# A change to a kernel

A Trainium2 kernel in raw Bass. Each change is traced through the code before it is run; then its result is given, and at the end why.

## The inputs

From the reference program:

~~~python
D_MODEL = 1024
BATCH = 1
SEQ = 128
DEPTH = 2
DEC_BATCH = 1
DEC_SEQ = 512
PAST_LEN = 128
GRID_W = 64
MIX_W = D_MODEL
N_HEADS = 4
QK_DIM = 64
V_DIM = 2 * QK_DIM
ATTN_W = N_HEADS * V_DIM
F_GROUPS = 4
F_CH = (MIX_W - ATTN_W) // F_GROUPS
FOURIER_W = F_GROUPS * F_CH
QK_W = N_HEADS * 2 * QK_DIM
IN_W = 2 * QK_W + ATTN_W + FOURIER_W
ROPE_THETA = 10000.0
Q_BLOCK = 128
D_FF = 2816
N_EXPERTS = 8
TOP_K = 2
D_FF_E = 1024
N_DENSE = (DEPTH + 1) // 2
N_MOE = DEPTH // 2
N_MOD = 6
EPS = 1e-6
kernel_name = "hybrid_diffattn_fnet_prefix_dit_step"
_drawn_inputs = setup_inputs
def setup_inputs(seed: int = 0) -> dict:
    key = jax.random.key(seed)
    ks = jax.random.split(key, 24)
    D = D_MODEL
    def nrm(k, shape, s):
        return jax.random.normal(k, shape, jnp.float32) * s
    return {
        "x_prompt": nrm(ks[0], (BATCH, SEQ, D), 1.0),
        "x_sample": nrm(ks[1], (DEC_BATCH, DEC_SEQ, D), 1.0),
        "cache_k": nrm(ks[2], (DEC_BATCH, DEPTH, PAST_LEN, N_HEADS, 2, QK_DIM), 1.0),
        "cache_v": nrm(ks[3], (DEC_BATCH, DEPTH, PAST_LEN, N_HEADS, V_DIM), 1.0),
        "c": nrm(ks[4], (DEC_BATCH, D), 1.0),
        "c_ctx": nrm(ks[5], (D,), 1.0),
        "g_attn_pre": 1.0 + nrm(ks[6], (DEPTH, D), 0.05),
        "g_attn_post": 1.0 + nrm(ks[7], (DEPTH, D), 0.05),
        "g_ffn_pre": 1.0 + nrm(ks[8], (DEPTH, D), 0.05),
        "g_ffn_post": 1.0 + nrm(ks[9], (DEPTH, D), 0.05),
        "w_ada": nrm(ks[10], (DEPTH, D, N_MOD * D), 0.5 * D ** -0.5),
        "b_ada": nrm(ks[11], (DEPTH, N_MOD * D), 0.01),
        "w_in": nrm(ks[12], (DEPTH, D, IN_W), D ** -0.5),
        "lam_params": nrm(ks[13], (DEPTH, 4, QK_DIM), 0.1),
        "g_subln": 1.0 + nrm(ks[14], (DEPTH, V_DIM), 0.05),
        "w_fnet": nrm(ks[15], (DEPTH, F_GROUPS, F_CH, F_CH), F_CH ** -0.5),
        "w_out": nrm(ks[16], (DEPTH, MIX_W, D), MIX_W ** -0.5),
        "w_gate": nrm(ks[17], (N_DENSE, D, D_FF), D ** -0.5),
        "w_up": nrm(ks[18], (N_DENSE, D, D_FF), D ** -0.5),
        "w_down": nrm(ks[19], (N_DENSE, D_FF, D), D_FF ** -0.5),
        "w_router": nrm(ks[20], (N_MOE, D, N_EXPERTS), D ** -0.5),
        "e_gate": nrm(ks[21], (N_MOE, N_EXPERTS, D, D_FF_E), D ** -0.5),
        "e_up": nrm(ks[22], (N_MOE, N_EXPERTS, D, D_FF_E), D ** -0.5),
        "e_down": nrm(ks[23], (N_MOE, N_EXPERTS, D_FF_E, D), D_FF_E ** -0.5),
    }
def setup_inputs(seed=0):
    import zlib
    import numpy as np
    out = dict(_drawn_inputs(seed))
    spreads = {}
    factors = {}
    for name, (base, spread) in spreads.items():
        noise = np.random.default_rng([zlib.crc32(name.encode()), seed]).standard_normal(out[name].shape)
        drawn = base * np.exp(spread * noise) if base else spread * noise
        out[name] = __import__('jax').numpy.asarray(drawn.astype(out[name].dtype))
    for name, factor in factors.items():
        out[name] = (out[name] * factor).astype(out[name].dtype)
    return out
~~~

## The kernel

This version passes the check below. Parts that the changes do not touch are left out, as marked.

~~~python
import math
from contextlib import ExitStack
import numpy as np
import concourse.bass as bass
from concourse import mybir
from concourse.alu_op_type import AluOpType as ALU
F32 = mybir.dt.float32
F32R = mybir.dt.float32r
U32 = mybir.dt.uint32
I32 = mybir.dt.int32
ACT = mybir.ActivationFunctionType
AX = mybir.AxisListType
D = 1024
KC = D // 128
L = 2
T_LAT, T_CTX, PAST = 512, 128, 128
T = T_LAT + T_CTX
NT = T // 128
H, QK, V = 4, 64, 128
G = 4
F_DENSE, F_EXP, E = 2816, 1024, 8
UNIT = 2048
RING = 3
FIRST = 8
# ... lines 25 to 36 left out
BANK = 512
# ... lines 38 to 57 left out
def stat_no(l, kind, t=0):
    if kind == "pre_a" and l == 0:
        return t + 1
    if kind == "sub":
        return l * 21 + 6
    base = {"post_a": 6 + 21 * l, "pre_f": 6 + 21 * l, "post_f": 16 + 21 * l, "pre_a": 16}[kind]
    if kind == "post_f" and l == L - 1:
        return base + t + 1
    if kind[:4] == "post":
        return base + max(2 * t - 1, 0) + 1
    return base + min(2 * t + 2, 2 * NT - 1) + 1
def stat_col(l, kind, t=0):
    return l * 40 + {"pre_a": 0, "sub": 20, "post_a": 5, "pre_f": 10, "post_f": 15}[kind] + t
# ... lines 71 to 76 left out
        self.i, self.per, self.at = i, per, list(self.total)
# ... lines 78 to 85 left out
        before, k = self.total[b], self.per.get(b, 0) if self.i is not None else 0
# ... lines 87 to 89 left out
def build(nc, dram, out):
# ... lines 91 to 93 left out
    with ExitStack() as ctx:
        def sem(name):
            return ctx.enter_context(nc.semaphore(name))
        top = [(nc.sbuf_base + 31) // 32 * 32]
        def at(name, shape, dt, offset):
            return nc.alloc_sbuf_tensor_at(name, shape, dt, offset=offset)
# ... lines 100 to 109 left out
        act_off = top[0]
        hn_h = sb("hn_h", [128, KC, T], F32R)
        hn_l = sb("hn_l", [128, KC, T], F32R)
        half_kc = KC // 2 * T * 4
        mx_h = at("mx_h", [128, KC, T], F32R, act_off)
        mx_l = at("mx_l", [128, KC, T], F32R, act_off + 2 * half_kc)
        junk = at("junk", [128, NT, D], F32, act_off)
        o_all = at("o_all", [128, NT, H * V], F32, act_off + half_kc)
        probs = at("probs", [128, 2, 2, T], F32, act_off + 3 * half_kc)
        o_sq = at("o_sq", [128, NT, H * V], F32, act_off + 3 * half_kc)
        eacc = at("eacc", [128, NT, D], F32, act_off)
        xg = at("xg", [128, KC, 2, SLOTS], F32R, act_off + 20480)
        y_l = [at("y_l0", [128, D], F32R, act_off + 36864), at("y_l1", [128, D], F32R, x_off + 14336)]
# ... lines 123 to 125 left out
        m_off = top[0]
        top[0] += 51200
        fT = at("fT", [128, G, T], F32, m_off)
        qT = at("qT", [128, H, T], F32, m_off + 10240)
        kT = at("kT", [128, H, T + PAST], F32, m_off + 20480)
        vt = at("vt", [128, NT + 1, H * V], F32, m_off + 32768)
        rope_t = at("rope_t", [128, T_LAT], F32, m_off + 45056)
# ... lines 133 to 139 stand in the diff
        hid_l = at("hid_l", [128, 2, T], F32R, m_off + 10240)
        acc = at("acc", [128, NT, D], F32, m_off + 25600)
        z = at("z", [128, NT, D], F32, m_off + 25600)
        ht_h = at("ht_h", [128, NT, D], F32R, m_off)
        ht_l = at("ht_l", [128, NT, D], F32R, m_off + 20480)
        junk2 = at("junk2", [128, NT, D], F32, m_off)
        pick = at("pick", [128, NT, SLOTS], F32R, m_off + 40960)
        pickT = at("pickT", [128, 2, T], F32R, m_off + 46080)
        gate_off = top[0]
        gate_bc = sb("gate_bc", [128, 2, D])
        w_fn = at("w_fn", [128, G * 128], F32, gate_off)
        m12 = at("m12", [128, G, 2, 128], F32, gate_off + 2048)
# ... lines 152 to 154 left out
        ident, rot, c128, s128 = (consts[:, 128 * i:128 * (i + 1)] for i in range(4))
# ... lines 156 to 169 left out
        ssq = sb("ssq", [128, L * 40])
        msq = sb("msq", [128, L * 40])
        rstd = sb("rstd", [128, L * 40])
# ... lines 173 to 177 left out
        gsub = sb("gsub", [128, L])
# ... lines 179 to 215 left out
        ps = ctx.enter_context(nc.psum_tensor("ps", [128, 8 * BANK], F32))
        def bank(b, lo, hi):
            return ps[:, b * BANK + lo:b * BANK + hi]
# ... lines 219 to 224 left out
        bank_full = [sem(f"bank_full{b}") for b in range(8)]
        bank_free = [sem(f"bank_free{b}") for b in range(8)]
        params_landed, x_landed = sem("params_landed"), sem("x_landed")
# ... lines 228 to 233 left out
        ssq_ready, rstd_ready = sem("ssq_ready"), sem("rstd_ready")
# ... lines 235 to 239 left out
        o_ready = sem("o_ready")
        sub_v_ready, sub_h_ready, mxa_ready = sem("sub_v_ready"), sem("sub_h_ready"), sem("mxa_ready")
        m12_ready = sem("m12_ready")
        zh_ready, zl_ready = sem("zh_ready"), sem("zl_ready")
# ... lines 244 to 260 left out
        fills = Fills()
# ... lines 262 to 269 left out
        def _(pe):
            mm = nc.tensor.matmul
            def fill(key, b):
                before = fills.next(key, b)
                if not (isinstance(before, int) and before == 0):
                    pe.wait_ge(bank_free[b], before)
            def all_read():
                for b in range(8):
                    if fills.total[b]:
                        pe.wait_ge(bank_free[b], fills.total[b])
# ... lines 280 to 350 left out
            def proj_in(l):
# ... lines 352 to 367 left out
                for u in range(6, 8):
                    n = unit_no["in", l, u]
                    pe.wait_ge(wl_ready, n + 1)
                    for t in range(NT):
# ... lines 372 to 378 left out
                        last.then_inc(bank_full[b], 1)
                all_read()
            def attention(l):
# ... lines 382 to 386 left out
                def turn_probs(s):
# ... lines 388 to 393 left out
                    last.then_inc(bank_full[4], 1)
                def values(s):
# ... lines 396 to 402 left out
                    last.then_inc(bank_full[6], 1)
                for s, (h, t) in enumerate(steps):
                    pe.wait_ge(rope_ready, 2 * H * l + 2 * h + 2)
# ... lines 406 to 415 left out
                    last.then_inc(bank_full[0], 1)
# ... lines 417 to 426 left out
                    if s and ADA_STEPS[l][t] == 0:
                        values(s - 1)
                if turn is not None:
                    ada_turn(turn)
                turn_probs(len(steps) - 1)
# ... lines 432 to 441 stand in the diff
                        b = 2 + (2 * t + g2) % 6
                        fill(("z", l, t, g2), b)
                        for g in (2 * g2, 2 * g2 + 1):
# ... lines 445 to 461 stand in the diff
                    for g in range(G):
# ... lines 463 to 468 stand in the diff
                                          start=(i == 0 and t == 0 and j == 0), stop=(i == 1 and t == 3 and j == 2),
                                          skip_group_check=True)
                        if i == 1:
# ... lines 472 to 477 stand in the diff
                        for j, (zz, w) in enumerate(((z_h, dft_h), (z_h, dft_l), (z_l, dft_h))):
# ... lines 479 to 485 stand in the diff
                    for hf in range(2):
                        b = 4 + 2 * cond + hf
                        fill(("gate_bc", g, cond, hf), b)
                        for c in range(4):
                            last = mm(bank(b, c * 128, (c + 1) * 128), gcol[:, 4 * hf + c, cond:cond + 1].broadcast_to([128, 128]),
                                      ident, start=True, stop=True)
# ... lines 492 to 509 stand in the diff
                            if kh == 1:
                                last.then_inc(bank_full[b], 1)
                            elif t == NT - 1:
                                last.then_inc(sums_used, 1)
            def hidden(l, key, n0, i, slots, k):
                for part, name in enumerate(("gate", "up")):
# ... lines 516 to 518 left out
                    for j in range(2):
                        b = 2 * j
                        fill((key, name, j), b)
                        three([bank(b, 0, HALF), bank(b + 1, 0, HALF)],
                              lambda w, kk, j=j: w[:, kk * COLS + j * 128:kk * COLS + j * 128 + 128],
                              [(0, HALF), (HALF, T)], slots[part], range(KC)).then_inc(bank_full[b], 1)
            def down(l, key, n, i, slot, k):
                pe.wait_ge(wl_ready, n + 1 + i * k)
                pe.wait_ge(hid_ready, 2 + (i * 2 if k else 2 * (N_BLK - 1)))
                for t in range(NT):
                    for hf in range(2):
# ... lines 530 to 537 left out
                        last.then_inc(bank_full[b], 1)
# ... lines 539 to 550 left out
            def gather(key, chunks):
                for c in chunks:
# ... lines 553 to 558 left out
                    last.then_inc(bank_full[b], 1)
            def experts():
# ... lines 561 to 585 left out
                def turn(i, tiles):
                    pe.wait_ge(xg_act, 4 + i * 4)
                    pe.wait_ge(xg_dve, 4 + i * 4)
                    for j, (kind, q) in enumerate(EXP_UNITS):
# ... lines 590 to 622 left out
                        if j == 1:
                            for st, b in ((0, 2), (1, 3)):
# ... lines 625 to 628 left out
                                last.then_inc(bank_full[b], 1)
# ... lines 630 to 633 left out
                            last.then_inc(bank_full[4], 1)
# ... lines 635 to 639 left out
                            last.then_inc(bank_full[5], 1)
# ... lines 641 to 646 left out
                    for r in range(2 * NT):
# ... lines 648 to 654 left out
                        last.then_inc(bank_full[r % 4], 1)
                pe.wait_ge(trips_ready, 1)
                trips = pe.value_load(trips_i[0:1, 0:1], min_val=E, max_val=ROUNDS * E)
                with pe.Fori(0, trips) as i:
# ... lines 659 to 663 left out
                    with pe.Else():
                        fills.total = list(before)
                        turn(i, 1)
                    fills.leave(1)
            pe.wait_ge(params_landed, 80)
            pe.wait_ge(pool_const, 2)
            fill(("lam",), 0)
            pe.wait_ge(lam_v, 1)
            mm(bank(0, 0, 2 * L), ones[0:64, :], lam2[:, :, :].rearrange("p l a -> p (l a)"),
               start=True, stop=True).then_inc(bank_full[0], 1)
            pe.wait_ge(cond_ready, 1)
            pe.wait_ge(dft_ready, 1)
            for u in range(FIRST):
                ada(u, 6 + u % 2)
                if u:
                    ada_turn(u - 1, 5)
            ada_turn(FIRST - 1, 5)
# ... lines 681 to 686 stand in the diff
                first = first_products(unit_no["gate", 0, 0], [(("first", 0), "gate", j) for j in range(2)])
                turn_norm(l, "pre_f", first if l == 0 else router_products)
                (dense, experts)[l]()
        def full(eng, key, i=0, back=0):
            b, first, k = fills.named[key]
            first -= back * k
            eng.wait_ge(bank_full[b], first + i * k if k else first)
# ... lines 694 to 710 left out
        def free(ins, key):
            ins.then_inc(bank_free[fills.named[key][0]], 1)
        @block.sync
        def _(sp):
            sp.dma_start(consts[:, :], dram["consts"]).then_inc(params_landed, 16)
            sp.dma_start(vcol[:, :, :], dram["vcol"]).then_inc(params_landed, 16)
            sp.dma_start(lamt[:, :, :], dram["lam"]).then_inc(params_landed, 16)
            sp.dma_start(w_rt[:, :, :], dram["w_router"]).then_inc(params_landed, 16)
            sp.dma_start(w_fn[:, :], dram["w_fnet"][0]).then_inc(params_landed, 16)
            def unit(n, i=0, k=0, slot=None):
# ... lines 721 to 725 left out
                src = dram["stream"][n] if not k else dram["stream"][bass.ds(n + i * k, 1)].rearrange("a p n -> p (a n)")
                sp.dma_start(raw[s][:, :], src).then_inc(raw_landed[s], 16)
            def expert(e, turn):
                for j in range(N_EU):
                    m = N_STATIC + j
# ... lines 731 to 737 stand in the diff
            for l in range(L):
                first = unit_no["in", l, 0]
                while n < first + RING + 1:
                    unit(n)
                    n += 1
                multiplied(sp, first)
                sp.dma_start(kT[:, :, T_LAT:T], dram["cache_k"][l]).then_inc(cache_landed, 16)
                sp.dma_start(vt[:, NT, :], dram["cache_v"][l]).then_inc(cache_landed, 16)
                ready = unit_no["in", l, 7] + 1
                while n < ready + RING:
                    unit(n)
                    n += 1
                sp.wait_ge(k_out, H * (l + 1))
                sp.wait_ge(v_out, 2 * NT * (l + 1))
                sp.dma_start(out["new_k"][l], kT[:, :, T:T + T_CTX]).then_inc(stored, 16)
                sp.dma_start(out["new_v"][l], vt[:, 4, :]).then_inc(stored, 16)
                if l == 1:
                    sp.wait_ge(x_ready, 2 * NT)
                    sp.dma_start(w_fn[:, :], dram["w_fnet"][1]).then_inc(params_landed, 16)
# ... lines 757 to 790 left out
        def _(pool):
# ... lines 792 to 795 left out
            def split(n, i=0, k=0, count=1):
                s = n % RING
                pool.wait_ge(wh_ready, n + 1 + i * k)
                nc.gpsimd.tensor_tensor(wl[s][:, :], raw[s][:, :], wh[s][:, :].bitcast(F32), ALU.subtract).then_inc(wl_ready, count)
            def rsqrt(l, kind, width, no, count=1):
                c = stat_col(l, kind, no)
                pool.wait_ge(ssq_ready, stat_no(l, kind, no))
                nc.gpsimd.tensor_scalar(msq[:, c:c + count], ssq[:, c:c + count], 1.0 / width, EPS, ALU.mult, ALU.add).then_inc(pool_step, 1)
                steps[0] += 1
                pool.wait_ge(pool_step, steps[0])
                nc.gpsimd.tensor_tensor(rstd[:, c:c + count], msq[:, c:c + count], mhalf[:, 0:count], ALU.pow).then_inc(rstd_ready, 1)
# ... lines 807 to 813 left out
            def upto(n1):
                nonlocal n
                while n < n1:
                    split(n)
                    n += 1
            for l in range(L):
                if l == 0:
# ... lines 821 to 827 stand in the diff
                upto(unit_no["cos", l, 0] + 2)
                rsqrt(l, "sub", V, 0, 20)
                upto(min(unit_no["gate", l, 0] + 1, N_STATIC))
                two_norms((l, "post_a"), (l, "pre_f"))
                if l == 0:
# ... lines 833 to 861 left out
        def _(act):
            chain = [0]
            def split(n, i=0, k=0):
# ... lines 865 to 868 left out
                nc.scalar.copy(wh[s][:, :], raw[s][:, :]).then_inc(wh_ready, 1)
            def square(l, kind, src, t, to):
                c = stat_col(l, kind, t)
                nc.scalar.activation(to[:, t, :], src[:, t, :], ACT.Square, accum_out=ssq[:, c:c + 1]).then_inc(ssq_ready, 1)
            def normalise(l, kind, t):
                act.wait_ge(rstd_ready, stat_no(l, kind, t))
                c = stat_col(l, kind, t)
                nc.scalar.activation(z[:, t, :], x[:, t, :], ACT.Copy, scale=rstd[:, c:c + 1]).then_inc(z_ready, 1)
# ... lines 877 to 914 left out
            nc.scalar.copy(dft_h[:, :], consts[:, 256:512]).then_inc(act_const, 1)
            nc.scalar.copy(rt_h[:, :, :], w_rt[:, :, :]).then_inc(act_const, 1)
# ... lines 917 to 926 left out
            for l in range(L):
                n_in = unit_no["in", l, 0]
                norm_high(l, "pre_a")
                for u in range(6):
                    ahead(n_in + u)
                    for j in range(2):
                        c = 2 * u + j
                        if c < 4:
                            full(act, ("in", l, c))
                            nc.scalar.copy(qT[:, c, :].rearrange("p (a n) -> p a n", a=2), pair(2 * (c % 4))).then_inc(q_out, 1)
                            act.wait_ge(q_out, H * l + c + 1)
                            act.nop().then_inc(bank_free[2 * (c % 4)], 1)
                        if c >= 8:
                            full(act, ("in", l, c))
                            nc.scalar.copy(fT[:, c - 8, :].rearrange("p (a n) -> p a n", a=2), pair(2 * (c % 4))).then_inc(f_out, 1)
                            act.wait_ge(f_out, G * l + c - 8 + 1)
                            act.nop().then_inc(bank_free[2 * (c % 4)], 1)
# ... lines 944 to 946 left out
                def turned(s):
                    full(act, ("aT", l, s))
                    w = T if s % NT < 4 else 128
                    nc.scalar.copy(aT[:, s % 2, 0:w], bank(4, 0, w)).then_inc(aT_ready, 1)
                    act.wait_ge(aT_ready, 20 * l + s + 1)
                    act.nop().then_inc(bank_free[4], 1)
                for s in range(H * NT):
# ... lines 954 to 957 left out
                    for m in range(2):
                        src = pair(2 * m) if t < 4 else bank(2 * m, 0, T_CTX)
                        dst = probs[:, s % 2, m, 0:T].rearrange("p (a n) -> p a n", a=2) if t < 4 else probs[:, s % 2, m, 0:T_CTX]
# ... lines 961 to 965 left out
                    act.nop().then_inc(bank_free[0], 1)
                    for _ in range(ADA_STEPS[l][t]):
                        ahead(nu)
                        nu += 1
                turned(H * NT - 1)
                for t in range(NT):
# ... lines 972 to 987 stand in the diff
                norm_high(l, "pre_f")
                nb = N_BLK
                if l == 1:
                    break
# ... lines 992 to 995 left out
                def high(i, k):
                    for j in range(2):
                        act.wait_ge(hv_ready, j + 1 + (i * 2 + 2 if k else 0))
                        nc.scalar.copy(hid_h[:, j, :], sg[:, j, :]).then_inc(hid_h_ready, 1)
# ... lines 1000 to 1003 left out
                act.nop().then_inc(bank_free[0], 1)
                act.nop().then_inc(bank_free[2], 1)
# ... lines 1006 to 1008 left out
                with act.Fori(0, nb - 1) as i:
# ... lines 1010 to 1014 left out
                    act.nop().then_inc(bank_free[0], 1)
                    act.nop().then_inc(bank_free[2], 1)
# ... lines 1017 to 1028 left out
            def exp_split(j, i):
                m = N_STATIC + j
                act.wait_ge(raw_landed[m % RING], 16 * (m // RING + 1) + i * (16 * N_EU // RING))
                nc.scalar.copy(wh[m % RING][:, :], raw[m % RING][:, :]).then_inc(wh_ready, 1)
            for j in range(RING):
                exp_split(j, 0)
            for t in range(NT):
                for i, ht in enumerate((ht_h, ht_l)):
                    full(act, ("ht", i, t))
                    b = fills.named["ht", i, t][0]
                    nc.scalar.copy(ht[:, t, :], ps[:, b * BANK:b * BANK + D]).then_inc(ht_ready, 1)
                    act.wait_ge(ht_ready, 2 * t + i + 1)
                    act.nop().then_inc(bank_free[b], 1)
# ... lines 1042 to 1095 left out
        def _(dve):
            v = nc.vector
            chain = [0]
            def link(ins):
                chain[0] += 1
                ins.then_inc(dve_step, 1)
                dve.wait_ge(dve_step, chain[0])
# ... lines 1103 to 1108 left out
            def ada_col(l, u):
                full(dve, ("ada_col", l, u))
                b = fills.named["ada_col", l, u][0]
                v.tensor_tensor(modc[:, l, 2 * u:2 * u + 2, :], bank(b, BANK - 4, BANK).rearrange("p (j a) -> p j a", j=2),
                                vcol[:, l, V_BADA + 2 * u:V_BADA + 2 * u + 2].unsqueeze(2).broadcast_to([128, 2, 2]),
                                ALU.add).then_inc(mod_ready, 1)
                dve.wait_ge(mod_ready, 24 * l + u + 1)
                dve.nop().then_inc(bank_free[b], 1)
            def modulation(l, kind):
# ... lines 1118 to 1120 left out
                v.tensor_tensor(mulc[:, m, :, :], mulc[:, m, :, :],
                                vcol[:, l, vg:vg + KC].unsqueeze(2).broadcast_to([128, KC, 2]), ALU.mult).then_inc(mul_ready, 1)
            def norm_low(l, kind):
                m = 2 * l + (kind == "pre_f")
                for c in range(KC):
                    dve.wait_ge(nrm_h_ready, KC * m + c + 1)
                    v.tensor_tensor(hn_l[:, c, :], nrm_v[:, c % 2, :], hn_h[:, c, :].bitcast(F32), ALU.subtract).then_inc(hn_ready, 1)
# ... lines 1128 to 1133 left out
            def attention(l):
                col = None
                todo = [(0, u) for u in range(8, 24)] + [(1, u) for u in range(8)] if l == 0 else [(1, u) for u in range(8, 24)]
                def drain_o(s):
                    h, t = divmod(s, NT)
                    full(dve, ("o", l, s))
                    v.tensor_copy(o_all[:, t, h * V:(h + 1) * V], bank(6, 0, V)).then_inc(o_ready, 1)
                    dve.wait_ge(o_ready, 21 * l + s + 1)
                    dve.nop().then_inc(bank_free[6], 1)
                for s in range(H * NT):
# ... lines 1144 to 1152 left out
                    v.tensor_scalar(nmx[:, :], smx[:, :], -SCALE, None, ALU.mult).then_inc(nmax_ready, 1)
                    dve.wait_ge(exp_ready, 40 * l + 2 * s + 2)
                    link(v.reciprocal(rsum[:, :], ssum[:, :]))
                    link(v.tensor_scalar(rneg[:, :], rsum[:, 1:2], nlam[:, l:l + 1], None, ALU.mult))
                    p0, p1 = probs[:, s % 2, 0, 0:w], probs[:, s % 2, 1, 0:w]
                    link(v.tensor_scalar(p0, p0, rsum[:, 0:1], None, ALU.mult))
                    v.scalar_tensor_tensor(out=p0, in0=p1, scalar=rneg[:, 0:1], in1=p0, op0=ALU.mult, op1=ALU.add).then_inc(a_ready, 1)
# ... lines 1160 to 1164 left out
                        if s and a == 0:
                            drain_o(s - 1)
                    if s and ADA_STEPS[l][t] == 0:
                        drain_o(s - 1)
                assert not todo
# ... lines 1170 to 1189 stand in the diff
                        dve.wait_ge(zh_ready, 10 * l + r + 1)
                        v.tensor_tensor(z_l[:, t, 2 * g2:2 * g2 + 2, :], bank(2 + r % 6, 0, 512).rearrange("p (g e) -> p g e", g=2),
# ... lines 1192 to 1215 stand in the diff
                    dve.wait_ge(mf_ready, 2 * G * l + g + 1)
                    dve.nop().then_inc(bank_free[g], 1)
                dve.wait_ge(mf_h_ready, 5 * l + 5)
                v.tensor_tensor(mx_l[:, 4:8, T_LAT:T], bank(4, 0, 512).rearrange("p (g n) -> p g n", g=4),
# ... lines 1220 to 1225 stand in the diff
                v.tensor_tensor(gcol[:, :, :], modc[:, l, vec * KC:(vec + 1) * KC, :],
                                vcol[:, l, gain:gain + KC].unsqueeze(2).broadcast_to([128, KC, 2]), ALU.mult).then_inc(gcol_ready, 1)
            def gate_rows(g):
                for cond in range(2):
                    for hf in range(2):
                        full(dve, ("gate_bc", g, cond, hf))
                        v.tensor_copy(gate_bc[:, cond, hf * 512:(hf + 1) * 512], bank(4 + 2 * cond + hf, 0, 512)).then_inc(gate_ready, 1)
                dve.wait_ge(gate_ready, 4 * (g + 1))
                for b in range(4, 8):
                    dve.nop().then_inc(bank_free[b], 1)
            def residual(l, kind, t):
                r = 2 * l + (kind == "post_f")
                y = eacc if (l, kind) == (1, "post_f") else acc
                dve.wait_ge(rstd_ready, stat_no(l, kind, t))
                c = stat_col(l, kind, t)
                link(v.scalar_tensor_tensor(out=y[:, t, :], in0=y[:, t, :], scalar=rstd[:, c:c + 1],
# ... lines 1242 to 1244 left out
                v.tensor_tensor(x[:, t, :], x[:, t, :], y[:, t, :], ALU.add).then_inc(x_ready, 1)
            def products(l, key, i, k):
                for j in range(2):
                    full(dve, (key, "up", j), i)
                    view = sg[:, j, :].rearrange("p (a n) -> p a n", a=2)
                    v.tensor_tensor(view, view, pair(2 * j), ALU.mult).then_inc(hv_ready, 1)
                dve.wait_ge(hv_ready, 2 + (i * 2 + 2 if k else 0))
                dve.nop().then_inc(bank_free[0], 1)
                dve.nop().then_inc(bank_free[2], 1)
            def low_hidden(l, i, k):
                for j in range(2):
                    dve.wait_ge(hid_h_ready, j + 1 + (i * 2 + 2 if k else 0))
                    v.tensor_tensor(hid_l[:, j, :], sg[:, j, :], hid_h[:, j, :].bitcast(F32), ALU.subtract).then_inc(hid_ready, 1)
            def add_down(l, key, i, k, rs):
                for r in rs:
# ... lines 1260 to 1262 left out
                    v.tensor_tensor(a, a, bank(4 + r % 4, 0, 512), ALU.add).then_inc(bank_free[4 + r % 4], 1)
            def route():
# ... lines 1265 to 1267 left out
                dve.nop().then_inc(bank_free[0], 1)
                full(dve, ("logits",))
                link(v.tensor_copy(logit[:, :, :].rearrange("p t e -> p (t e)"), bank(0, 0, NT * E)))
                dve.nop().then_inc(bank_free[0], 1)
# ... lines 1272 to 1275 left out
                v.tensor_tensor(gdif[:, :], top8[:, :, 1], top8[:, :, 0], ALU.subtract).then_inc(gexp_ready, 1)
# ... lines 1277 to 1327 left out
            def experts():
# ... lines 1329 to 1333 left out
                with dve.Fori(0, trips) as i:
# ... lines 1335 to 1375 left out
                    for r in range(2 * NT):
# ... lines 1377 to 1379 left out
                        v.tensor_tensor(a, a, bank(r % 4, 0, 512), ALU.add).then_inc(bank_free[r % 4], 1)
                dve.drain().then_inc(y_ready, NT)
            params = 80
            dve.wait_ge(params_landed, params)
            lt = lamt[:, :, :].rearrange("p l (a b) -> p l a b", a=2)
            v.tensor_tensor(lam2[:, :, :], lt[:, :, :, 0], lt[:, :, :, 1], ALU.mult).then_inc(lam_v, 1)
            dve.wait_ge(cond_act, 2)
            v.tensor_tensor(cond_p[:, :, 2:4], cond_s[:, :, :], cond_p[:, :, 0:2].bitcast(F32), ALU.subtract).then_inc(cond_ready, 1)
            dve.wait_ge(act_const, 2)
            v.tensor_tensor(dft_l[:, :], consts[:, 256:512], dft_h[:, :].bitcast(F32), ALU.subtract).then_inc(dft_ready, 1)
            v.tensor_tensor(rt_l[:, :, :], w_rt[:, :, :], rt_h[:, :, :].bitcast(F32), ALU.subtract).then_inc(dft_ready, 1)
# ... lines 1391 to 1396 left out
            def low_first(n):
                dve.wait_ge(wh_ready, n + 1)
                v.tensor_tensor(wl[n % RING][:, :], raw[n % RING][:, :], wh[n % RING][:, :].bitcast(F32), ALU.subtract).then_inc(wl_first, 1)
# ... lines 1400 to 1407 left out
            for l in range(L):
                norm_low(l, "pre_a")
                for c in range(4, 8):
# ... lines 1411 to 1416 left out
                    v.tensor_copy(kT[:, c - 4, T:T + T_CTX], bank(b + 1, T_LAT - HALF, HALF)).then_inc(k_out, 1)
                    dve.wait_ge(k_out, H * l + c - 3)
                    dve.nop().then_inc(bank_free[b], 1)
                for c in range(2 * H):
                    full(dve, ("rot", l, c))
                    a = (qT if c % 2 == 0 else kT)[:, c // 2, 0:T_LAT]
                    link(v.tensor_tensor(rope_t[:, :], bank(c, 0, T_LAT), sin_r, ALU.mult))
                    dve.nop().then_inc(bank_free[c], 1)
                    link(v.tensor_tensor(a, a, cos_r, ALU.mult))
                    v.tensor_tensor(a, a, rope_t[:, :], ALU.add).then_inc(rope_ready, 1)
                    dve.wait_ge(rope_ready, 2 * H * l + c + 1)
                for u in range(2):
                    for t in range(NT):
                        full(dve, ("val", l, u, t))
# ... lines 1431 to 1436 stand in the diff
                def mixed(hf, t):
                    full(dve, ("mix", l, hf, t))
                    b = (5 * hf + t) % 8
                    v.tensor_copy(acc[:, t, hf * 512:(hf + 1) * 512], bank(b, 0, 512)).then_inc(y_ready if hf else dve_step, 1)
                    if hf == 0:
# ... lines 1442 to 1445 left out
                    dve.nop().then_inc(bank_free[b], 1)
# ... lines 1447 to 1449 left out
                gate_column(2 * l + 1)
# ... lines 1451 to 1469 left out
                def summed(t):
                    rs = (2 * t, 2 * t + 1)
                    add_down(l, ("last", l), 0, 0, rs)
                    for r in rs:
                        dve.wait_ge(bank_free[4 + r % 4], fills.named[(("last", l), "down", r)][1])
                    dve.nop().then_inc(y_ready, 1)
# ... lines 1476 to 1506 left out
def kernel(x_prompt, x_sample, cache_k, cache_v, c, c_ctx, g_attn_pre, g_attn_post, g_ffn_pre, g_ffn_post,
# ... lines 1508 to 1511 left out
    A = np.asarray
    consts, cos5, sin5 = shape_constants()
    def wide(w, u):
        return A(w)[:, u * COLS:(u + 1) * COLS].reshape(KC, 128, COLS).transpose(1, 0, 2).reshape(128, UNIT)
    def rows(w, r, n):
        w = A(w)[r:r + n]
        return w.reshape(n // 128, 128, w.shape[1]).transpose(1, 0, 2).reshape(128, UNIT)
    in_cols = [0, 1, 2, 3, 6, 7, 4, 5]
    units = plan_units()
    stream = np.empty((len(units), 128, UNIT), np.float32)
    for n, (kind, l, u) in enumerate(units):
        e, q = divmod(u, EXP_BLK)
        if kind == "ada":
            stream[n] = wide(w_ada[l], u)
        elif kind == "in":
            stream[n] = wide(w_in[l], in_cols[u])
        elif kind == "cos":
            stream[n] = cos5
# ... lines 1530 to 1536 stand in the diff
            stream[n] = wide(w_up[0], u) if l == 0 else wide(e_up[0][e], q)
        else:
            stream[n] = rows(w_down[0], u * COLS, COLS) if l == 0 else rows(e_down[0][e], q * COLS, COLS)
    vrows = np.zeros((L, 128, 128), np.float32)
    for l in range(L):
        parts = [b_ada[l], g_attn_pre[l], g_attn_post[l], g_ffn_pre[l], g_ffn_post[l], c[0], c_ctx, g_subln[l]]
        flat = np.concatenate([A(p).reshape(-1, 128) for p in parts], axis=0)
        vrows[l, :flat.shape[0]] = flat
    x_all = np.concatenate([A(x_sample)[0], A(x_prompt)[0]], axis=0)
    arrays = {
        "stream": stream,
# ... lines 1548 to 1550 left out
        "lam": A(lam_params).transpose(2, 0, 1),
# ... lines 1552 to 1568 left out
~~~

## The check

Each version is built for the chip and then run in the instruction-level simulator with its race detector on. The run must end, and the outputs must be finite and agree with the reference within bounds. A version can fail by a data race, a semaphore race, a deadlock, NaN or inf, wrong values, a read of memory that it has not written, or a refusal by the build. The simulator fills memory that was never written with NaN and refuses most reads of bytes that still belong to an earlier tile. The race detector takes semaphore waits and drains, with what follows from them, as order. Queue order serves between TensorE's matmuls and transposes, except in the row-tile case below; on another engine it does not order a compute instruction's write after an earlier compute instruction's read, whatever the distance. It also counts as data races, when nothing orders them, two engines on one PSUM bank and 32-partition quadrant, reads included; two matmuls from different row tiles of one tiling mode into one bank and quadrant; and two Pool instructions in which different Q7 cores both read or both write the same 16 partitions, the cores being counted from each operand's start partition. A wait on an engine's compute instruction covers its earlier compute instructions. Most reads of SBUF or PSUM bytes last written under another tensor's name are refused, padding included.

## Change 1, to the kernel above

~~~diff
--- before.py
+++ after.py
@@ -133,7 +133,8 @@
         aT = at("aT", [128, 2, T], F32, m_off + 45056)
         z_h = at("z_h", [128, NT, G, 256], F32R, m_off + 10240)
         z_l = at("z_l", [128, NT, G, 256], F32R, m_off + 30720)
-        sub_v = at("sub_v", [128, 2, T], F32, act_off + 3 * half_kc)
+        o_norm = at("o_norm", [128, NT, H * V], F32, m_off)
+        sub_v = at("sub_v", [128, 2, T], F32, m_off + 10240)
         nrm_v = at("nrm_v", [128, 2, T], F32, m_off)
         sg = at("sg", [128, 2, T], F32, m_off)
         hid_h = at("hid_h", [128, 2, T], F32R, m_off + 5120)
@@ -432,10 +433,13 @@
                 values(len(steps) - 1)
                 assert n == unit_no["cos", l, 0], (l, n, unit_no["cos", l, 0])
                 all_read()
-            def fourier(l):
+            def channel_transform(l):
+                if l == 1:
+                    pe.wait_ge(params_landed, 96)
                 for i, m in enumerate((c128, s128)):
                     fill(("m12", l, i), i)
                     mm(bank(i, 0, 512), m, w_fn[:, :], start=True, stop=True).then_inc(bank_full[i], 1)
+            def fourier(l):
                 pe.wait_ge(m12_ready, 2 * (l + 1))
                 for t in range(NT):
                     for g2 in range(2):
@@ -445,17 +449,6 @@
                             last = mm(bank(b, 256 * (g % 2), 256 * (g % 2) + 256), fT[:, g, t * 128:(t + 1) * 128],
                                       m12[:, g, :, :].rearrange("p a e -> p (a e)"), start=True, stop=True)
                         last.then_inc(bank_full[b], 1)
-                all_read()
-                pe.wait_ge(o_ready, 20 * (l + 1) + l + 1)
-                for h in range(H):
-                    b = 2 * h
-                    fill(("sub", l, h), b)
-                    for t in range(NT):
-                        last = nc.tensor.transpose(bank(b, t * 128, (t + 1) * 128), o_all[:, t, h * V:(h + 1) * V], ident)
-                    last.then_inc(bank_full[b], 1)
-                all_read()
-                gate_rows(2 * l)
-                pe.wait_ge(zl_ready, 2 * NT * (l + 1))
                 for i, name in enumerate(("cos", "sin")):
                     n = unit_no[name, l, 0]
                     pe.wait_ge(wl_ready, n + 1)
@@ -463,6 +456,8 @@
                         if i == 0:
                             fill(("mf", l, g), g)
                         for t in range(4):
+                            if i == 0:
+                                pe.wait_ge(zl_ready, 2 * NT * l + 2 * t + g // 2 + 1)
                             for j, (zz, w) in enumerate(((z_h, wh), (z_h, wl), (z_l, wh))):
                                 last = mm(bank(g, 0, T_LAT), zz[:, t, g, i * 128:(i + 1) * 128],
                                           w[n % RING][:, t * 512:(t + 1) * 512],
@@ -472,6 +467,7 @@
                             last.then_inc(bank_full[g], 1)
                         elif g == G - 1:
                             last.then_inc(sums_used, 1)
+                pe.wait_ge(zl_ready, 2 * NT * (l + 1))
                 fill(("mfc", l), 4)
                 for g in range(G):
                     for i in range(2):
@@ -479,7 +475,16 @@
                             last = mm(bank(4, g * 128, (g + 1) * 128), zz[:, 4, g, i * 128:(i + 1) * 128],
                                       w[:, i * 128:(i + 1) * 128], start=(i == 0 and j == 0), stop=(i == 1 and j == 2))
                 last.then_inc(bank_full[4], 1)
-                all_read()
+                pe.wait_ge(o_ready, 21 * (l + 1))
+                for h in range(H):
+                    b = (6, 0, 2, 4)[h]
+                    if h == 1:
+                        all_read()
+                    fill(("sub", l, h), b)
+                    for t in range(NT):
+                        last = nc.tensor.transpose(bank(b, t * 128, (t + 1) * 128), o_norm[:, t, h * V:(h + 1) * V], ident)
+                    last.then_inc(bank_full[b], 1)
+                gate_rows(2 * l)
             def gate_rows(g):
                 pe.wait_ge(gcol_ready, g + 1)
                 for cond in range(2):
@@ -492,18 +497,19 @@
                         last.then_inc(bank_full[b], 1)
             def proj_out(l):
                 pe.wait_ge(mf_ready, 2 * G * (l + 1))
-                pe.wait_ge(mxa_ready, H * (l + 1))
                 for hf in range(2):
                     for kh in range(2):
                         n = unit_no["out", l, 2 * hf + kh]
                         pe.wait_ge(wl_ready, n + 1)
+                        if kh == 1:
+                            pe.wait_ge(mxa_ready, H * (l + 1))
                         for t in range(NT):
                             b = (5 * hf + t) % 8
                             if kh == 0:
                                 fill(("mix", l, hf, t), b)
                             for k in range(4):
                                 for j, (xp, w) in enumerate(((mx_h, wh), (mx_h, wl), (mx_l, wh))):
-                                    last = mm(bank(b, 0, 512), xp[:, 4 * kh + k, t * 128:(t + 1) * 128],
+                                    last = mm(bank(b, 0, 512), xp[:, 4 * (1 - kh) + k, t * 128:(t + 1) * 128],
                                               w[n % RING][:, k * 512:(k + 1) * 512],
                                               start=(kh == 0 and k == 0 and j == 0), stop=(kh == 1 and k == 3 and j == 2),
                                               skip_group_check=True)
@@ -681,6 +687,7 @@
             for l in range(L):
                 turn_norm(l, "pre_a", first_products(unit_no["in", l, 0], [("in", l, 0), ("in", l, 1)]))
                 proj_in(l)
+                channel_transform(l)
                 attention(l)
                 fourier(l)
                 proj_out(l)
@@ -731,7 +738,7 @@
                     sp.wait_ge(wl_ready, m - RING + 1 + turn * N_EU)
                     sp.dma_start(raw[m % RING][:, :], dram["stream"][bass.ds(m + e * N_EU, 1)].rearrange("a p n -> p (a n)")).then_inc(raw_landed[m % RING], 16)
             n = 0
-            while n < 2 * RING:
+            while n < FIRST:
                 unit(n)
                 n += 1
             sp.dma_start(x[:, :, :], dram["x"]).then_inc(x_landed, 16)
@@ -821,7 +828,7 @@
                     for n in range(1, FIRST):
                         if n not in vector_low:
                             split(n, count=1 + (n - 1 in vector_low))
-                        if n == FIRST - 2:
+                        if n == FIRST - 1:
                             for t in range(NT):
                                 rsqrt(0, "pre_a", D, t)
                     n = FIRST
@@ -972,16 +979,17 @@
                     for g2 in range(2):
                         full(act, ("z", l, t, g2))
                         nc.scalar.copy(z_h[:, t, 2 * g2:2 * g2 + 2, :], bank(2 + (2 * t + g2) % 6, 0, 512).rearrange("p (g e) -> p g e", g=2)).then_inc(zh_ready, 1)
-                for h in range(H):
-                    act.wait_ge(sub_v_ready, H * l + h + 1)
-                    nc.scalar.copy(mx_h[:, h, :], sub_v[:, h % 2, :]).then_inc(sub_h_ready, 1)
                 ahead(unit_no["cos", l, 0])
                 ahead(unit_no["sin", l, 0])
+                act.wait_ge(o_ready, 21 * (l + 1))
                 for g in range(G):
                     full(act, ("mf", l, g))
                     nc.scalar.copy(mx_h[:, 4 + g, 0:T_LAT], bank(g, 0, T_LAT)).then_inc(mf_h_ready, 1)
                 full(act, ("mfc", l))
                 nc.scalar.copy(mx_h[:, 4:8, T_LAT:T], bank(4, 0, 512).rearrange("p (g n) -> p g n", g=4)).then_inc(mf_h_ready, 1)
+                for h in range(H):
+                    act.wait_ge(sub_v_ready, H * l + h + 1)
+                    nc.scalar.copy(mx_h[:, h, :], sub_v[:, h % 2, :]).then_inc(sub_h_ready, 1)
                 for u in range(4):
                     ahead(unit_no["out", l, u])
                 two_norms((l, "post_a"), (l, "pre_f"), junk2)
@@ -1170,20 +1178,14 @@
                 if col:
                     ada_col(*col)
                 drain_o(H * NT - 1)
-            def fourier(l):
+            def channel_transform(l):
                 for i in range(2):
-                    if i == 0 and l == 1:
-                        dve.wait_ge(params_landed, 96)
                     full(dve, ("m12", l, i))
                     v.tensor_scalar(m12[:, :, i, :], bank(i, 0, 512).rearrange("p (g e) -> p g e", g=G),
                                     1.0 if i == 0 else -1.0, None, ALU.mult).then_inc(m12_ready, 1)
                     dve.wait_ge(m12_ready, 2 * l + i + 1)
                     dve.nop().then_inc(bank_free[i], 1)
-                gate_column(2 * l)
-                link(v.tensor_tensor(o_sq[:, :, :], o_all[:, :, :], o_all[:, :, :], ALU.mult))
-                c = stat_col(l, "sub")
-                v.tensor_reduce(ssq[:, c:c + 20], o_sq[:, :, :].rearrange("p t (h e) -> p (t h) e", h=H), AX.X, ALU.add).then_inc(ssq_ready, 1)
-                dve.wait_ge(ssq_ready, stat_no(l, "sub"))
+            def fourier(l):
                 for t in range(NT):
                     for g2 in range(2):
                         r = 2 * t + g2
@@ -1192,24 +1194,14 @@
                                         z_h[:, t, 2 * g2:2 * g2 + 2, :].bitcast(F32), ALU.subtract).then_inc(zl_ready, 1)
                         dve.wait_ge(zl_ready, 10 * l + r + 1)
                         dve.nop().then_inc(bank_free[2 + r % 6], 1)
+                gate_column(2 * l)
+                link(v.tensor_tensor(o_sq[:, :, :], o_all[:, :, :], o_all[:, :, :], ALU.mult))
+                c = stat_col(l, "sub")
+                v.tensor_reduce(ssq[:, c:c + 20], o_sq[:, :, :].rearrange("p t (h e) -> p (t h) e", h=H), AX.X, ALU.add).then_inc(ssq_ready, 1)
+                dve.wait_ge(ssq_ready, stat_no(l, "sub"))
                 dve.wait_ge(rstd_ready, stat_no(l, "sub"))
-                o3 = o_all[:, :, :].rearrange("p t (h e) -> p (t h) e", h=H)
-                v.tensor_tensor(o3, o3, rstd[:, c:c + 20].unsqueeze(2).broadcast_to([128, 20, V]), ALU.mult).then_inc(o_ready, 1)
-                def low(h):
-                    dve.wait_ge(sub_h_ready, H * l + h + 1)
-                    v.tensor_tensor(mx_l[:, h, :], sub_v[:, h % 2, :], mx_h[:, h, :].bitcast(F32), ALU.subtract).then_inc(mxa_ready, 1)
-                for h in range(H):
-                    full(dve, ("sub", l, h))
-                    if h >= 2:
-                        dve.wait_ge(mxa_ready, H * l + h - 1)
-                    v.tensor_scalar(sub_v[:, h % 2, :], bank(2 * h, 0, T), gsub[:, l:l + 1], None, ALU.mult).then_inc(sub_v_ready, 1)
-                    dve.wait_ge(sub_v_ready, H * l + h + 1)
-                    dve.nop().then_inc(bank_free[2 * h], 1)
-                    if h:
-                        low(h - 1)
-                low(H - 1)
-                gate_rows(2 * l)
-                dve.wait_ge(mxa_ready, H * (l + 1))
+                v.tensor_tensor(o_norm[:, :, :].rearrange("p t (h e) -> p (t h) e", h=H), o_all[:, :, :].rearrange("p t (h e) -> p (t h) e", h=H),
+                                rstd[:, c:c + 20].unsqueeze(2).broadcast_to([128, 20, V]), ALU.mult).then_inc(o_ready, 1)
                 for g in range(G):
                     dve.wait_ge(mf_h_ready, 5 * l + g + 1)
                     v.tensor_tensor(mx_l[:, 4 + g, 0:T_LAT], bank(g, 0, T_LAT), mx_h[:, 4 + g, 0:T_LAT].bitcast(F32), ALU.subtract).then_inc(mf_ready, 1)
@@ -1220,6 +1212,21 @@
                                 mx_h[:, 4:8, T_LAT:T].bitcast(F32), ALU.subtract).then_inc(mf_ready, 4)
                 dve.wait_ge(mf_ready, 2 * G * (l + 1))
                 dve.nop().then_inc(bank_free[4], 1)
+                def low(h):
+                    dve.wait_ge(sub_h_ready, H * l + h + 1)
+                    v.tensor_tensor(mx_l[:, h, :], sub_v[:, h % 2, :], mx_h[:, h, :].bitcast(F32), ALU.subtract).then_inc(mxa_ready, 1)
+                for h in range(H):
+                    full(dve, ("sub", l, h))
+                    b = fills.named["sub", l, h][0]
+                    if h >= 2:
+                        dve.wait_ge(mxa_ready, H * l + h - 1)
+                    v.tensor_scalar(sub_v[:, h % 2, :], ps[:, b * BANK:b * BANK + T], gsub[:, l:l + 1], None, ALU.mult).then_inc(sub_v_ready, 1)
+                    dve.wait_ge(sub_v_ready, H * l + h + 1)
+                    dve.nop().then_inc(bank_free[b], 1)
+                    if h:
+                        low(h - 1)
+                low(H - 1)
+                gate_rows(2 * l)
             def gate_column(g):
                 l, f = divmod(g, 2)
                 vec, gain = ((GT_A, V_GAPOST), (GT_F, V_GFPOST))[f]
@@ -1431,6 +1438,7 @@
                         v.tensor_copy(vt[:, t, u * 256:(u + 1) * 256], bank((5 * u + t) % 8, 0, 256)).then_inc(v_out, 1)
                         dve.wait_ge(v_out, 2 * NT * l + 5 * u + t + 1)
                         dve.nop().then_inc(bank_free[(5 * u + t) % 8], 1)
+                channel_transform(l)
                 attention(l)
                 fourier(l)
                 modulation(l, "pre_f")
@@ -1530,7 +1538,7 @@
         elif kind == "sin":
             stream[n] = sin5
         elif kind == "out":
-            stream[n] = rows(A(w_out[l])[:, (u // 2) * 512:(u // 2 + 1) * 512], (u % 2) * 512, 512)
+            stream[n] = rows(A(w_out[l])[:, (u // 2) * 512:(u // 2 + 1) * 512], (1 - u % 2) * 512, 512)
         elif kind == "gate":
             stream[n] = wide(w_gate[0], u) if l == 0 else wide(e_gate[0][e], q)
         elif kind == "up":
~~~

### Trace

1. The hunks, in order.
- Allocation: `o_norm` is new at m_off. `sub_v` moves to m_off+10240.
- PE: `fourier` loses its m12 products to a new `channel_transform` (banks 0 and 1, with a `params_landed` wait for l == 1).
- PE: an `all_read`, the old sub transposes and `gate_rows` leave the middle of `fourier`. The cos loop gains per-t `zl_ready` waits.
- PE: the transposes follow `mfc`, read `o_norm`, and use banks 6, 0, 2, 4 with one `all_read` at h == 1.
- PE `proj_out`: `mxa_ready` is awaited at kh == 1, and chunks become 4*(1-kh)+k.
- Order: `channel_transform` sits between `proj_in` and `attention`.
- SP: 8 units precede the x load instead of 6. Pool: the first rsqrts follow n == 7.
- ACT: mx_h 4..7 is written before 0..3, behind `o_ready`.
- DVE: m12 is copied before attention, normalisation goes to `o_norm`, and sub and gate work comes last.
- Host: the out rows are swapped.

2. Bytes. T is 640 and half_kc is 10240. `fT` and `o_norm` both fill m_off+0..10240. `z_h` is 10240..30720 and `z_l` 30720..51200. `sub_v` takes 5120 B at 10240..15360, inside `z_h`. `o_all` is act_off+10240..20480, which is mx_h chunks 4..7. `o_sq` is act_off+30720..40960, which is mx_l chunks 4..7. No space grows.

3. Can `o_norm` overwrite `fT` too early? DVE runs all ten z_l subtractions first, and each stands behind the z product chain ending in `bank_full` and `zh_ready`. Trip t=4, g2=1 is the last reader of `fT`. Its completion precedes the DVE write. PE reads `o_norm` only after `pe.wait_ge(o_ready, 21 * (l + 1))`, and o_ready is 20 drains plus 1 per layer: 21, then 42. Closed.

4. Can `sub_v` land on `z_h` still being read? DVE writes it after `full(dve, ("sub", l, h))`. The sub transposes follow every mf and mfc matmul, and the Trainium skill's TensorE page says matmuls complete in program order. DVE's own z_h reads were waited through zl_ready. For h=2 slot 0 is reused behind `mxa_ready` 4l+1, and for h=3 slot 1 behind 4l+2. Closed.

5. mx_h 4..7 over `o_all`: ACT waits `o_ready` 21(l+1), after the normalising read. mx_l 4..7 over `o_sq`: DVE waited on ssq_ready (6 for l=0, 27 for l=1) after the reduce. Both hold.

6. Transposes span two banks, five blocks of 128 columns. h=0 writes bank 6 and the first 128 columns of bank 7. `fill` waits only on bank_free[6], so who frees bank 7? Its z user is r=5, and `pe.wait_ge(zl_ready, 2 * NT * (l + 1))` before mfc covers that read. h=1 runs `all_read`. DVE frees bank 6 after its h=0 copy without needing h=1, so no cycle arises. Pairs 0/1, 2/3 and 4/5 are then clean. gate_rows bank 4 waits for h=3's release, which also covers bank 5.

7. Cos loop: l=0, t=0, g=0 waits for 1; t=2, g=2 for 6; t=3, g=3 for 8. Each matches r=2t+g//2 plus one. mf banks 2 and 3 fill after z r=6 and r=7 are freed; bank 4 after r=8. Good.

8. `w_fn` and `m12` lie under `gate_bc`. For l=1, SP reloads w_fn after x_ready 10, when both layer-0 residuals have read gate_bc. PE waits for params_landed 96 (80+16), and DVE's m12 write follows PE's product. SP needs k_out and v_out from DVE, both produced before DVE's `channel_transform(l)`. No cycle shows.

9. proj_out pairs chunks 4..7 at kh=0 with rows 512..1023, then chunks 0..3 with rows 0..511, as the host rearranged. mf_ready reaches 4+4 per layer, and mxa_ready 4. Values agree.

10. SP startup: units 6 and 7 reuse raw slots 0 and 1, whose earlier contents Pool or DVE must split. Pool's x-dependent rsqrt now follows n=7. ACT's first-split order is in omitted lines, so the printed text shows no cycle.

11. Neighbours of the moved m12 products. PE now issues `mm(bank(i, 0, 512), m, w_fn[:, :], ...)` into banks 0 and 1 and goes straight to `attention(l)`. Formerly the next users were z banks 2..7, and an `all_read` came before anything spanned bank 1. Does the new neighbour span bank 1? ACT reads scores as `pair(2 * m) if t < 4`, so step s=0 (t=0) has scores in banks 0/1 and 2/3. The release is one `act.nop().then_inc(bank_free[0], 1)`, and the production signal one `last.then_inc(bank_full[0], 1)`. The kernel counts the pair 0/1 here by its even bank.

12. What holds the first score write in bank 1 behind DVE's m12 read there? DVE trip i=0 waits for bank_full[0], reads bank 0, waits m12_ready 2l+1, and frees bank 0. Only then does trip i=1 read bank 1, wait m12_ready 2l+2, and free bank 1. A PE fill of bank 0 is met after trip i=0 alone. The printed `pe.wait_ge(rope_ready, 2 * H * l + 2 * h + 2)` asks for 2 at l=0 and 10 at l=1, increments that DVE made before the value copies and so before `channel_transform`. PE awaits `m12_ready` 2(l+1) only in `fourier`, after attention. The `all_read` closing `proj_in` precedes the m12 fills and cannot cover them.

13. Could another guard exist? The score fill itself and lines 382 to 386 and 406 to 414 are omitted. An additional fill of bank 1 would need its own release in attention, and the printed release is of bank 0; the convention for bank pairs in `proj_in` and `hidden` is also even banks only. From s=1 the ACT release, which rests on DVE's nmax work, orders matters, so only s=0 is exposed, in both layers.

14. The effect: PE writes bank 1, all quadrants, while DVE's `v.tensor_scalar(m12[:, :, i, :], bank(i, 0, 512)...)` for i=1 reads it. The Trainium skill's PSUM page calls for guarding by bank and quadrant and says such a pair raises a collision. The detector needs no actual overlap; an unordered pair suffices.

15. Weighing: the `o_norm`, `sub_v` and mx overlays, the waits and the weight swap close. The remaining fault is bank 1 between m12's second half and the first scores, met early in layer 0. The forecast is a data race, with reserve for the omitted score lines.

Verdict before the run: it fails with a data race (chance of passing: 27 in 100).

### Result

The version failed with a data race.

~~~text
PsumBankConflict: PSUM bank conflict (core 0): DVE READ(ps) and the earlier PE WRITE(ps) both use PSUM bank 1, partitions 0-31, and nothing orders them: the earlier instruction is PE instruction #1013 and engine DVE is only synchronized with PE instructions through #1011.
Prior Instruction I-1287 :  PE Matmult out=[dt.float32@ps_set+512:[[4096, 128], [1, 320]]] in=[dt.float32@kT_77_set+320:[[3072, 64], [1, 320]], dt.float32@qT_76_set:[[2560, 64], [1, 128]]] start_tensor_calc=True stop_tensor_calc=True tile_size=(64, 128) tile_position=(0, 0) 
Current Instruction I-10106 : DVE TensorScalarPtr wait:S[bank_full1]>=4 out=[dt.float32@m12_98_set+128:[[1024, 128], [256, 4], [1, 128]]] in=[dt.float32@ps_set+512:[[4096, 128], [1, 512]], -1] op0=AluOpType.mult reverse0=False op1=AluOpType.bypass reverse1=False apply_transpose=False is_tensor_scalar_addr=False is_scalar_tensor_tensor=False is_tensor_tensor_scan=False negate_second_output=False  update:S[m12_ready]++1
~~~

## Trying a fix

Step 12 found it: PE #1013 writes bank 1 from `kT` and `qT` while DVE's second m12 read, waiting for `bank_full1` 4, is unordered. Awaiting `m12_ready` 2(l+1) before attention covers both halves and both layers.

~~~diff
--- before.py
+++ after.py
@@ -440,6 +440,6 @@
                     fill(("m12", l, i), i)
                     mm(bank(i, 0, 512), m, w_fn[:, :], start=True, stop=True).then_inc(bank_full[i], 1)
+                pe.wait_ge(m12_ready, 2 * (l + 1))
             def fourier(l):
-                pe.wait_ge(m12_ready, 2 * (l + 1))
                 for t in range(NT):
                     for g2 in range(2):
~~~

DVE raises `m12_ready` on completing each read, so the first scores now follow both reads. Later z products keep that order, because `channel_transform` precedes `fourier` on PE. DVE reaches its own `channel_transform` without needing attention, so no cycle appears, and every count stays the same. The risk left is a later fault hidden behind this one, in the reordered transposes or omitted lines; their printed guards close. Chance of passing: 87 in 100.

The patched version passed the check.

The run confirms that awaiting both m12 reads before attention removes the reported conflict, with the rest of change 1 in place; the patched version was not run on a chip. The patch cures the fault. It gives up one overlap: PE can no longer start the first scores while DVE is still copying the second m12 half. By the printed code an `all_read()` closing PE's `channel_transform` would order the same reads, but that was not run.

## Why change 1 failed

The rule comes from the check: two engines on one PSUM bank and 32-partition quadrant must be ordered, reads included. Here DVE releases bank 0 before it reads bank 1, so that release orders nothing on bank 1; a release given after both banks are read would. Before the change, `pe.wait_ge(m12_ready, 2 * (l + 1))` followed the two products at once. The Trainium skill's PSUM page says a real overlap raises PSUM_COLLISION and spoils reads; DVE could also read scores as m12. The chip is exposed, though no chip run is shown.

The trace in hindsight. The forecast before the change was right, by the right cause. Steps 11 and 12 decided it, and they hold.

Step 13 rested on the left-out score fill. The message settles that doubt for the bank it names: nothing orders DVE's read and PE's write #1013, so no left-out fill did. Step 1 undercounts: the diff takes two `all_read` calls from the middle of `fourier` and one from its end, but the forecast does not rest on that count. That layer 1 is exposed too follows from the same printed code, but no run showed it apart. The patched version keeps the overlays, waits and weight swap that steps 2 to 10 closed, and its pass supports them in the simulator.

To carry over. When a product and its drain move in front of code that uses PSUM bank pairs counted by the even bank, check that the drain of the odd bank is ordered before the pair's first write, by a wait on that drain or on a release given after it. Also look for a later wait that used to cover it before the move.
